# A change to a kernel

A Trainium2 kernel in raw Bass for eight cores. Each change is traced through the code before it is run; then its result is given, and at the end why.

## The inputs

From the reference program:

~~~python
D_MODEL = 1024
BATCH = 1
SEQ = 1024
DEPTH = 1
CHUNK = 64
Q_BLOCK = 128
HEAD_DIM = 64
NORM_EPS = 1e-6
DA_HEADS = 4
DA_QK_WIDTH = DA_HEADS * 2 * HEAD_DIM
DA_V_WIDTH = DA_HEADS * 2 * HEAD_DIM
SW_HEADS = 8
SW_KV_HEADS = 2
SW_WINDOW = 128
SW_PREV_CHUNKS = SW_WINDOW // CHUNK - 1
SW_Q_WIDTH = SW_HEADS * HEAD_DIM
SW_KV_WIDTH = SW_KV_HEADS * HEAD_DIM
SSM_INNER = D_MODEL
SSM_HEAD_DIM = 64
SSM_HEADS = SSM_INNER // SSM_HEAD_DIM
SSM_GROUPS = 2
SSM_STATE = 128
SSM_CONV = 4
SSM_CONV_DIM = SSM_INNER + 2 * SSM_GROUPS * SSM_STATE
MLP_HIDDEN = 4 * D_MODEL
N_BRANCHES = 3
IN_SPLITS = (DA_QK_WIDTH, DA_QK_WIDTH, DA_V_WIDTH,
             SW_Q_WIDTH, SW_KV_WIDTH, SW_KV_WIDTH,
             SSM_INNER, SSM_CONV_DIM, SSM_HEADS,
             N_BRANCHES * D_MODEL)
D_IN_PROJ = sum(IN_SPLITS)
BRANCH_WIDTHS = (DA_V_WIDTH, SW_Q_WIDTH, SSM_INNER)
BRANCH_IN = sum(BRANCH_WIDTHS)
N_ALIBI_HEADS = SW_HEADS + DA_HEADS
SW_SLOPES = ALIBI_SLOPES[:SW_HEADS]
~~~

The reference program's inputs, by name, type and shape, before any split over the cores:

~~~text
x: float32 [1, 1024, 1024]
c: float32 [1, 1024]
ada_w: float32 [1, 1024, 6144]
ada_b: float32 [1, 6144]
norm_mix_g: float32 [1, 1024]
w_in: float32 [1, 1024, 7952]
da_lambda_q1: float32 [1, 64]
da_lambda_k1: float32 [1, 64]
da_lambda_q2: float32 [1, 64]
da_lambda_k2: float32 [1, 64]
da_subln_g: float32 [1, 128]
sw_sinks: float32 [1, 8]
ssm_conv_w: float32 [1, 4, 1536]
ssm_conv_b: float32 [1, 1536]
ssm_dt_bias: float32 [1, 16]
ssm_A_log: float32 [1, 16]
ssm_D: float32 [1, 16]
ssm_norm_g: float32 [1, 1024]
w_branch: float32 [1, 2048, 1024]
w_out: float32 [1, 1024, 1024]
norm_mlp_g: float32 [1, 1024]
w_mlp1: float32 [1, 1024, 4096]
w_mlp2: float32 [1, 4096, 1024]
final_norm_g: float32 [1024]
~~~

## The kernel

This version passes the check below. Parts that the changes do not touch are left out, as marked.

~~~python
from contextlib import ExitStack
import numpy as np
import concourse.bass as bass
from concourse import mybir
F32 = mybir.dt.float32
F32R = mybir.dt.float32r
ALU = mybir.AluOpType
ACT = mybir.ActivationFunctionType
AX = mybir.AxisListType
CORES = 8
P = 128
T = 1024
D = 1024
KT = D // P
NB = T // P
OWN = T - P
HALF = 512
# ... lines 18 to 22 left out
GROUPS = 2
GH = 8
HEADS = GROUPS * GH
# ... lines 26 to 72 left out
ADA_SUMS = [(s, h) for s in range(2, 6) for h in range(2)]
# ... lines 74 to 77 left out
MIX_GROUPS = 4
ADA_AFTER = {"conv1": 4, "conv2": 3, "conv3": 4, "conv4": 3, "conv5": 4, "conv6": 3, "conv7": 3, "C": 2, "conv8": 3, "conv9": 3}
# ... lines 80 to 97 left out
C_SUBLN = C_D + HEADS
C_DTB = C_SUBLN + 1
C_ALOG = C_DTB + HEADS
C_SINK = C_ALOG + HEADS
C_VALID = C_SINK + SW_HEADS
C_C = C_VALID + NB
C_ALL = C_C + KT
K_ID, K_TRI, K_LOW, K_SUM, K_SEL, K_ALL = 0, P, 2 * P, 3 * P, 3 * P + HEADS, 3 * P + HEADS + 1
# ... lines 106 to 114 left out
def build(nc, x_in, x_own_in, mix_in, ada_in, w_in, dt_in, par_in, con_in, da_tab, sw_tab, lam_in, fin_in, out):
    with ExitStack() as ctx:
        def sb(name, shape, dt=F32):
            return ctx.enter_context(nc.sbuf_tensor(name, shape, dt))
        h_hi = sb("h_hi", [P, KT, T], F32R)
        h_lo = sb("h_lo", [P, KT, T], F32R)
        raw = sb("raw", [P, RAW, D])
        w_hi = sb("w_hi", [P, SPLIT, D], F32R)
        w_lo = sb("w_lo", [P, SPLIT, D], F32R)
        area = sb("area", [P, 8, T])
        ring = sb("ring", [P, ADA_RING, T])
        maps = sb("maps", [P, 3, T])
        ybuf = sb("ybuf", [P, T])
        xtok = sb("xtok", [P, T])
        swb = sb("swb", [P, T])
        bias = sb("bias", [P, T])
        qda = sb("qda", [P, DA_HEADS * P])
        b_own = sb("b_own", [P, GROUPS * P])
        c_own = sb("c_own", [P, GROUPS * P])
        con = sb("con", [P, K_ALL])
        par = sb("par", [P, C_ALL])
# ... lines 136 to 142 stand in the diff
        a_da = sb("a_da", [P, 1])
        rms = sb("rms", [P, 6, KT])
        lam = sb("lam", [P, 8])
        exp_a = sb("exp_a", [P, HEADS])
        negsink = sb("negsink", [P, SW_HEADS])
        mx = sb("mx", [P, 4])
        mxp = sb("mxp", [P, 4])
        sm = sb("sm", [P, 2])
        rc = sb("rc", [P, 2])
        swm = sb("swm", [P, 6, SW_HEADS])
        sums = sb("sums", [P, 8])
# ... lines 154 to 160 stand in the diff
        dtm = maps[:, 2, :].rearrange("p (n x) -> p n x", n=8)
        ssm_state = bias
        tok, xd, btok = (2, 3), (4, 5), (6, 7)
        raw_units = [raw[:, n] for n in range(RAW)] + [area[:, 0], area[:, 1], area[:, 2], swb[:], maps[:, 0], maps[:, 1]]
        residual_rows, gate_mix_rows, gate_mlp_rows = area[:, 6, :], area[:, 7, :], ybuf[:]
        softmax_map = [ring[:, 0], maps[:, 0], maps[:, 1], maps[:, 2]]
        branch_gate = {"c": ring[:, 1], "b": ring[:, 2], "a": ring[:, 3]}
        maps_turned = [ybuf, swb, bias, xtok]
        acc = [ctx.enter_context(nc.psum_tensor(f"acc{i}", [P, T], F32)) for i in range(2)]
        tr = ctx.enter_context(nc.psum_tensor("tr", [P, T], F32))
# ... lines 171 to 177 stand in the diff
            mix_in0 mix_in1 mix_in2 mix_in3 mix_in4 mix_in5 mix_in6 mix_in7 raw_in0 raw_in1 raw_in2 raw_in3
# ... lines 179 to 186 stand in the diff
            sw_scored sw_biased sw_negmax sw_exped sw_weighted sw_turned sw_turned_sb sw_out sw_copied
            scored biased negmax exped weighted da_turned da_turned_sb pv_done
            o_clipped o_sq o_root o_rooted o_ready
            o_hi_c o_hi_b o_hi_a merged merged_turned merged_hi merged_lo
            x1_ready x1_sq x1_ms x1_root x1_norm x1_turned x2_full x2_full_dve x2_hi x2_lo
            hid_ready hid_turned hid_hi hid_lo f_ready f_sq f_ms f_root f_gained f_inverted f_out f_out_act""".split():
            S[name] = ctx.enter_context(nc.semaphore(name))
# ... lines 194 to 228 left out
        def _(sp):
            def mix_piece(q):
                if q >= MIX_BUFFERS:
                    sp.wait_ge(S["mix_fed"], q - MIX_BUFFERS + 1)
                sp.dma_start(mix_buffers[q % MIX_BUFFERS], mix_in[q]).then_inc(mix_s[q % MIX_BUFFERS], 16)
            def ada_piece(p):
                slot = p % ADA_RING
                if p < ADA_RING:
                    sp.wait_ge(S["mix_fed"], MIX_PIECES - ADA_RING + p + 1)
                elif slot == ADA_PIECES - 1:
                    sp.wait_ge(S["ada_cols"], p // ADA_PIECES)
                else:
                    sp.wait_ge(S["ada_step"], p - ADA_RING + 2)
                sp.dma_start(ring[:, slot, :], ada_in[p]).then_inc(ada_s[slot], 16)
            sp.dma_start(par[:], par_in).then_inc(S["par_in"], 16)
            for k in range(KT):
# ... lines 245 to 253 stand in the diff
                sp.wait_ge(S["mix_fed"], MIX_PIECES - MIX_BUFFERS + n + 1)
                sp.dma_start(raw_unit(n), w_in[n]).then_inc(raw_loaded(n)[0], 16)
            sp.wait_ge(S["x_scaled"], KT)
            sp.dma_start(maps[:, 0:2, :].rearrange("p a t -> p (a t)"), sw_tab).then_inc(S["sw_tab_in"], 16)
            piece = 0
            due = {LAST_UNIT[name] + RAW + SPLIT - 1: count for name, count in ADA_AFTER.items()}
            for n in range(RAW, N_UNITS):
                if raw_before(n) is not None:
                    sp.wait_ge(*lo_ready(raw_before(n)))
                else:
                    sp.wait_ge(*((S["scored"], 2), (S["scored"], 4), (S["scored"], 6), (S["pv_done"], 2),
                                 (S["da_turned"], 2), (S["da_turned"], 3))[RAW_SLOT[n] - RAW])
                sp.dma_start(raw_unit(n), w_in[n]).then_inc(raw_loaded(n)[0], 16)
# ... lines 267 to 269 left out
            sp.wait_ge(S["f_out"], 1)
            sp.dma_start(out[:, HALF:T], area[:, 3, HALF:T]).then_inc(S["out_saved"], 16)
            sp.wait_ge(S["out_saved"], 32)
        @block.gpsimd
        def _(pool):
            def lo(n):
                pool.wait_ge(S["hi_ready"], n + 1)
                pool.tensor_tensor(w_lo[:, n % SPLIT], raw_unit(n), w_hi[:, n % SPLIT].bitcast(F32), ALU.subtract
                                   ).then_inc(S["lo_pool"], 1)
            for n in range(2, N_UNITS):
                if lo_on_pool(n):
                    lo(n)
        @block.tensor
        def _(pe):
# ... lines 284 to 289 left out
            def columns_job(name, where, moving_ready=None, ks=range(KT)):
                if ks[0] == 0:
                    buffer_free(name)
                for i, n in enumerate(UNITS_OF[name]):
                    split_ready(n)
                    at, start, stop = where(i)
                    pieces = [(c, min(c + HALF, stop)) for c in range(start, stop, HALF)]
                    for k in ks:
                        if moving_ready is not None:
                            moving_ready(k)
                        w = slice(k * P, (k + 1) * P)
                        for t, (wt, h) in enumerate(((w_hi, h_hi), (w_hi, h_lo), (w_lo, h_hi))):
                            for a, z in pieces:
                                mm = pe.matmul(result(name)[:, at + a - start:at + z - start], wt[:, n % SPLIT, w], h[:, k, a:z],
                                               start=k == 0 and t == 0, stop=k == KT - 1 and t == 2)
                    if ks[-1] == KT - 1:
                        mm.then_inc(S["unit_done"], 1)
            def rows_job(name, tile_of, first=0, tile_ready=None, part=None):
# ... lines 308 to 310 left out
                for i in part or range(len(units)):
                    n = units[i]
                    split_ready(n)
                    for kk in range(2):
# ... lines 315 to 317 left out
                        w = slice(kk * HALF, (kk + 1) * HALF)
                        for t, (x, wt) in enumerate(((h_hi, w_hi), (h_hi, w_lo), (h_lo, w_hi))):
# ... lines 320 to 322 left out
            def ada_columns(n, dst):
                pe.wait_ge(S["ada_sum"], ADA_PIECES * (n + 1))
                for j in range(4):
                    at = HALF + j * P
                    mm = pe.matmul(dst[:, j:j + 1], ring[:, ADA_RING - 1, at:at + P], ones[:, 0:1], start=True, stop=True)
                mm.then_inc(S["ada_cols"], 1)
            def ada_rest(n):
                section, half = ADA_SUMS[n]
                at = section * KT + half * 4
                ada_columns(n, ms[:, at:at + 4])
            def mix_rows(j):
                for t in range(2):
                    q, at = 2 * j + t, (j % 2) * 2 * P + t * P
                    pe.wait_ge(mix_s[q % MIX_BUFFERS], 16 * (q // MIX_BUFFERS) + 16)
                    for k in range(KT):
                        g = 32 * (k % MIX_GROUPS)
                        mm = pe.matmul(st[g:g + 32, at:at + P], c_sb[:, k:k + 1].to_broadcast([P, 32]),
                                       mix_buffers[q % MIX_BUFFERS][:, k * P:(k + 1) * P],
                                       start=k < MIX_GROUPS, stop=k >= KT - MIX_GROUPS, tile_position=(0, g))
                    mm.then_inc(S["mix_fed"], 1)
            def mix_turn(j):
                pe.wait_ge(S["mix_rows"], j + 1)
                if j:
                    pe.wait_ge(S["mix_taken"], j)
                for t in range(2):
                    at = (j % 4) * 2 * P + t * P
# ... lines 349 to 368 stand in the diff
            def turn(i):
                pe.wait_ge(*freed(f"conv{i}"))
                if i:
                    pe.wait_ge(S["tok_ready"], i)
                for c in range(NB):
                    mm = pe.transpose(tr[:, c * P:(c + 1) * P], area[:, i % 2, c * P:(c + 1) * P], id_)
                mm.then_inc(S["turned"], 1)
            def state(i):
# ... lines 377 to 380 left out
                    pe.wait_ge(S["decay_ready"], 1)
                if i == 4:
                    pe.wait_ge(S["state_saved"], 1)
                for c in range(NB - 1):
                    blk = slice(c * P, (c + 1) * P)
                    mm = pe.matmul(st[:, (i % 4) * P:(i % 4 + 1) * P], area[:, btok[g], blk], area[:, xd[i % 2], blk],
                                   start=c == 0, stop=c == NB - 2)
# ... lines 388 to 418 stand in the diff
            ada_rest(0)
            turn(0)
            columns_job("conv3", whole, None, first_half)
            pe.wait_ge(S["dt_ready"], 1)
            last = (NB - 1) * HEADS
            decays = dtm[:, 0, :]
            pe.matmul(st[:, P:P + last], low, decays[:, 0:last], start=True, stop=False)
            for c in range(NB - 2, 0, -1):
                pe.matmul(st[:, P:P + c * HEADS].rearrange("p (c h) -> p c h", h=HEADS), ones[:],
                          decays[:, c * HEADS:(c + 1) * HEADS].unsqueeze(1).to_broadcast([P, c, HEADS]),
                          start=False, stop=c == 1)
            pe.matmul(st[:, 2 * P:2 * P + HEADS], tri, decays[:, last:last + HEADS], start=True, stop=True
                      ).then_inc(S["cs_ready"], 1)
            columns_job("conv3", whole, None, second_half)
# ... lines 433 to 435 left out
            columns_job("conv4", whole)
# ... lines 437 to 439 left out
            columns_job("conv5", whole)
# ... lines 441 to 446 left out
            columns_job("conv6", whole)
            ada_rest(3)
            state(3)
            columns_job("conv7", whole)
            ada_rest(4)
            turn(6)
            columns_job("C", lambda i: (i * CW, OWN - TAPS, T))
            turn(7)
            state(4)
            columns_job("conv8", whole)
            ada_rest(5)
            state(5)
            columns_job("conv9", whole)
# ... lines 460 to 467 left out
            for c in range(2):
                for k in range(KT):
                    n, w = UNITS_OF["swkv"][k // 4], slice((k % 4) * 2 * P, (k % 4 + 1) * 2 * P)
                    for t, (x, wt) in enumerate(((h_hi, w_hi), (h_hi, w_lo), (h_lo, w_hi))):
# ... lines 472 to 620 left out
            def both(hi, lo, count):
                pe.wait_ge(S[hi], count)
                pe.wait_ge(S[lo], count)
# ... lines 624 to 691 left out
            def hidden_turn(j):
# ... lines 693 to 698 left out
                for i in range(4):
                    at = (j % 2) * HALF + i * P
                    mm = pe.transpose(tr[:, at:at + P], ring[:, 0, at:at + P], id_)
# ... lines 702 to 714 left out
        def _(act):
            split = [0]
            def hi(n):
# ... lines 718 to 720 left out
                act.activation(w_hi[:, n % SPLIT], raw_unit(n), ACT.Copy).then_inc(S["hi_ready"], 1)
# ... lines 722 to 730 left out
            def root(dst, src, width, signal):
                act.activation(dst, src, ACT.Sqrt, bias=eps[:, 0:1], scale=1.0 / width).then_inc(signal, 1)
            act.wait_ge(S["ready"], 2)
            act.activation(sums[:, 0:1], eps[:, 0:1], ACT.Sqrt).then_inc(S["root_loaded"], 1)
            def root_of_sum(dst, second, squared, first_ready, signal):
                act.wait_ge(*squared)
                act.wait_ge(*first_ready)
                act.activation(dst, second, ACT.Sqrt, bias=sums[:, 2:3], scale=1.0 / D).then_inc(signal, 1)
            for k in range(KT):
# ... lines 740 to 746 stand in the diff
                    act.wait_ge(S["mix_cols"], j - 3)
                act.activation(xtok[:, (j % 4) * 2 * P:(j % 4 + 1) * 2 * P], st[:, (j % 2) * 2 * P:(j % 2 + 1) * 2 * P], ACT.Copy
                               ).then_inc(S["mix_rows"], 1)
# ... lines 750 to 770 stand in the diff
                window_hi(k)
            next_hi()
            next_hi()
            def conv_par(i, n):
                at = C_CONV + i * (TAPS + 1) + n
                return par[:, at:at + 1]
            def tap(i):
# ... lines 778 to 783 stand in the diff
                    act.wait_ge(S["b_own_ready"], i - 1)
                act.activation(area[:, i % 2, :], result(name)[:], ACT.Identity, bias=conv_par(i, 4), scale=conv_par(i, 3)
                               ).then_inc(S["tap_done"], 1)
            def silu(i):
                act.wait_ge(S["turned"], i + 1)
                if i < GROUPS:
                    act.activation(area[:, btok[i], :], tr[:], ACT.Silu).then_inc(S["tok_ready"], 1)
                else:
# ... lines 792 to 794 left out
                    act.activation(area[:, tok[j % 2], 0:OWN], tr[:, 0:OWN], ACT.Silu)
                    act.activation(xtok[:, j * P:(j + 1) * P], tr[:, OWN:T], ACT.Silu).then_inc(S["tok_ready"], 1)
            def own_b(g):
                act.wait_ge(*freed(f"conv{g}"))
                act.activation(b_own[:, g * P:(g + 1) * P], area[:, g, OWN:T], ACT.Silu).then_inc(S["b_own_ready"], 1)
            def save_state(g):
                act.wait_ge(S["state_done"], 4 * g + 4)
# ... lines 802 to 809 stand in the diff
            act.activation(dtm[:, 2, :], dtm[:, 1, :], ACT.Exp, scale=-1.0)
            act.activation(exp_a[:], par[:, C_ALOG:C_ALOG + HEADS], ACT.Exp).then_inc(S["dt_exp"], 1)
            own_b(0)
            own_b(1)
            tap(2)
            silu(0)
            act.wait_ge(S["cs_ready"], 1)
            last = (NB - 1) * HEADS
            act.activation(dtm[:, 5, 0:last], st[:, P:P + last], ACT.Exp)
            act.activation(dtm[:, 6, 0:HEADS], st[:, 2 * P:2 * P + HEADS], ACT.Exp).then_inc(S["cs_exps"], 1)
# ... lines 820 to 822 left out
            take("z0", ybuf[:, 0:HALF], HALF, ACT.Silu)
# ... lines 824 to 828 left out
            take("z1", ybuf[:, HALF:T], HALF, ACT.Silu)
# ... lines 830 to 836 left out
            for g in range(GROUPS):
                act.activation(c_own[:, g * P:(g + 1) * P], result("C")[:, g * CW + TAPS:(g + 1) * CW], ACT.Identity,
                               bias=conv_par(10 + g, 4), scale=conv_par(10 + g, 3)).then_inc(S["c_tapped"], 1)
# ... lines 840 to 847 left out
            take("swq", qda[:], HALF, ACT.Copy)
# ... lines 849 to 853 left out
            act.activation(blocks_of(area[:, 1, HALF:HALF + 2 * P]), rows[:, :, 0:P], ACT.Copy)
            act.activation(blocks_of(swb[:, HALF + 2 * P:T]), rows[:, :, P:2 * P], ACT.Copy).then_inc(freed("swkv")[0], 1)
            take("q", area[:, 1, 0:HALF], HALF, ACT.Copy)
            save_state(1)
            def decay_within(g):
                act.wait_ge(S["l_masked"], g + 1)
                for r in range(GH):
                    h = g * GH + r
                    tile = area[:, 4 + g, r * P:(r + 1) * P]
                    last = act.activation(tile, tile, ACT.Exp, bias=dtm[:, 6, HEADS + h:HEADS + h + 1])
                last.then_inc(S["l_exp"], 1)
            decay_within(0)
            take("turn_swqk", swb[:, 0:HALF + 2 * P], HALF + 2 * P, ACT.Copy)
            take("k0", area[:, 0, :], T, ACT.Copy)
            decay_within(1)
            take("turn_q", qda[:], HALF, ACT.Copy)
            def gate(b, h):
                take(f"gate_{b}{h}", branch_gate[b][:, h * HALF:(h + 1) * HALF], HALF, ACT.Sigmoid)
            act.wait_ge(S["ada_cols"], len(ADA_SUMS))
# ... lines 873 to 879 left out
            for g in range(GROUPS):
                cols = slice(g * HALF, (g + 1) * HALF)
                act.activation(area[:, 6, cols], ybuf[:, cols], ACT.Square, accum_out=sums[:, g:g + 1]).then_inc(S["y_sq"], 1)
            act.wait_ge(S["y_sq"], GROUPS)
            root(sums[:, 2:4], sums[:, 0:2], HALF, S["y_root"])
            act.dma_start(bias[:], da_tab[0]).then_inc(S["da_tab_in"], 16)
# ... lines 886 to 893 left out
            def sw_piece(r):
                act.wait_ge(S["sw_turned"], r + 1)
                act.activation(area[:, 6 + r, :], tr[:], ACT.Copy).then_inc(S["sw_turned_sb"], 1)
# ... lines 897 to 905 left out
            def da_exp(h):
                for m in range(2):
# ... lines 908 to 910 left out
                    act.activation(p, p, ACT.Exp, bias=mx[:, col:col + 1], accum_out=sm[:, m:m + 1]).then_inc(S["exped"], 1)
                if h + 1 < DA_HEADS:
                    act.dma_start(bias[:], da_tab[h + 1]).then_inc(S["da_tab_in"], 16)
            def values(j):
                take(f"v{j}", area[:, 4 + j, :], T, ACT.Copy)
            def turned_map(h):
                act.wait_ge(S["da_turned"], h + 1)
                act.activation(maps_turned[h][:], tr[:], ACT.Copy).then_inc(S["da_turned_sb"], 1)
# ... lines 919 to 926 left out
            act.activation(swb[:, 0:HALF], st0, ACT.Copy).then_inc(S["sw_copied"], 1)
# ... lines 928 to 945 left out
            act.activation(sums[:, 0:1], eps[:, 0:1], ACT.Sqrt).then_inc(S["root_loaded"], 1)
# ... lines 947 to 949 left out
            act.activation(bias[:, 0:HALF], xtok[:, 0:HALF], ACT.Square).then_inc(S["o_sq"], 1)
            act.activation(bias[:, HALF:T], xtok[:, HALF:T], ACT.Square, scale=2.0 ** -30).then_inc(S["o_sq"], 1)
# ... lines 952 to 961 left out
            for h in range(2):
                tiles, cols = slice(4 * h, 4 * h + 4), slice(h * HALF, (h + 1) * HALF)
                act.wait_ge(S["merged_turned"], h + 1)
                act.activation(h_hi[:, tiles, 2 * P:3 * P], four(tr[:, cols]), ACT.Copy).then_inc(S["merged_hi"], 1)
# ... lines 966 to 970 left out
            for h in range(2):
                cols = slice(h * HALF, (h + 1) * HALF)
                hi_to("out0", 6 + h)
                act.wait_ge(S["x1_ready"], h + 1)
                act.activation(bias[:, cols], residual_rows[:, cols], ACT.Square, accum_out=sums[:, 6 + h:7 + h]).then_inc(S["x1_sq"], 1)
            root_of_sum(sums[:, 3:4], sums[:, 7:8], (S["x1_sq"], 2), (S["x1_ms"], 1), S["x1_root"])
            hi_to("out1")
            take("rows_mlp", gate_mlp_rows, T, ACT.Copy)
            def x2_hi(n):
                act.wait_ge(*((S["x2_full_dve"], 1), freed("turn_x1"), (S["x2_full"], 1), (S["x2_full"], 2))[n])
                act.activation(h_hi[:, 2 * n:2 * n + 2, 3 * P:4 * P],
                               area[:, 5, n * 2 * P:(n + 1) * 2 * P].rearrange("p (a c) -> p a c", a=2), ACT.Copy
                               ).then_inc(S["x2_hi"], 1)
            for n in range(2):
                x2_hi(n)
                act.wait_ge(S["x1_turned"], 2)
                for k in (4 + 2 * n, 5 + 2 * n):
                    blk = slice(k * P, (k + 1) * P)
                    step = act.activation(area[:, 5, blk], result("turn_x1")[:, blk], ACT.Identity, bias=mod[:, 24 + k:25 + k],
# ... lines 990 to 993 left out
            def hidden_hi(j):
                act.wait_ge(S["hid_turned"], j + 1)
                act.activation(h_hi[:, j, HALF:T], tr[:, (j % 2) * HALF:(j % 2 + 1) * HALF], ACT.Copy).then_inc(S["hid_hi"], 1)
# ... lines 997 to 1004 left out
            act.wait_ge(S["root_loaded"], 2)
            for h in range(2):
                cols = slice(h * HALF, (h + 1) * HALF)
                act.wait_ge(S["f_ready"], h + 1)
                act.activation(bias[:, cols], residual_rows[:, cols], ACT.Square, accum_out=sums[:, h:h + 1]).then_inc(S["f_sq"], 1)
# ... lines 1010 to 1012 left out
            act.activation(first, first, ACT.Identity, scale=sums[:, 4:5]).then_inc(S["f_out_act"], 1)
# ... lines 1014 to 1016 left out
        def _(dve):
            own = Steps(dve, S["dve_own"])
            tt, stt, ts = dve.tensor_tensor, dve.scalar_tensor_tensor, dve.tensor_scalar
            split = [0]
            last = (NB - 1) * HEADS
            of = lambda ap, n: ap.rearrange("p (a b) -> p a b", b=n)
            def lo(n):
                dve.wait_ge(S["hi_ready"], n + 1)
                tt(w_lo[:, n % SPLIT], raw_unit(n), w_hi[:, n % SPLIT].bitcast(F32), ALU.subtract
                   ).then_inc(S["lo_dve"], 1)
            def lo_to(name, done=None):
                stop = min((LAST_UNIT[name] + 1 if done is None else UNITS_OF[name][0] + done) + SPLIT - 1, N_UNITS)
                for n in range(split[0], stop):
                    if not lo_on_pool(n):
                        lo(n)
                split[0] = max(split[0], stop)
            dve.memset(ones[:], 1.0).then_inc(S["ready"], 1)
            dve.memset(eps[:], EPS).then_inc(S["ready"], 1)
# ... lines 1035 to 1054 stand in the diff
            dve.wait_ge(S["con_in"], 16)
            own.mark(ts(negmask[:], tri, -1.0, -NEG, ALU.add, ALU.mult))
            summed = [0]
            def ada_sum(piece, loaded, i, before, start=0):
                first, second = piece[:, 0:HALF], piece[:, HALF:T]
                dve.wait_ge(*loaded)
                if i == start:
                    ts(first, first, c_sb[:, 2 * i:2 * i + 1], None, ALU.mult).then_inc(S["ada_step"], 1)
                else:
                    dve.wait_ge(S["ada_sum"], summed[0])
                    stt(out=first, in0=first, scalar=c_sb[:, 2 * i:2 * i + 1], in1=before[:, HALF:T],
                        op0=ALU.mult, op1=ALU.add).then_inc(S["ada_step"], 1)
                dve.wait_ge(S["ada_step"], summed[0] + 1)
                stt(out=second, in0=second, scalar=c_sb[:, 2 * i + 1:2 * i + 2], in1=first, op0=ALU.mult, op1=ALU.add
                    ).then_inc(S["ada_sum"], 1)
                summed[0] += 1
            def ada_piece(p):
                slot = p % ADA_RING
                ada_sum(ring[:, slot], (ada_s[slot], 16 * (p // ADA_RING) + 16), p % ADA_PIECES, ring[:, (p - 1) % ADA_RING])
# ... lines 1074 to 1078 left out
            def mix_gain(j):
                tiles = lambda ap: ap.rearrange("p (a b) -> p a b", a=2)[:, :, j:j + 1]
                dve.wait_ge(S["mix_cols"], j + 1)
                tt(tiles(mod[:, 0:2 * KT]), tiles(mix_columns), tiles(par[:, C_ADAB:C_ADAB + 2 * KT]), ALU.add
                   ).then_inc(S["mix_taken"], 1)
                dve.wait_ge(S["mix_taken"], j + 1)
                stt(out=a_mix[:, j:j + 1], in0=mod[:, KT + j:KT + j + 1], scalar=1.0, in1=par[:, C_GMIX + j:C_GMIX + j + 1],
                    op0=ALU.add, op1=ALU.mult).then_inc(S["mix_gain"], 1)
            def x_scaled(k):
                dve.wait_ge(S["mix_gain"], k + 1)
                stt(out=area[:, k, :], in0=area[:, k, :], scalar=a_mix[:, k:k + 1], in1=rstd, op0=ALU.mult, op1=ALU.mult
                    ).then_inc(S["x_scaled"], 1)
            def h_low(k):
# ... lines 1092 to 1103 stand in the diff
                mix_gain(k)
                x_scaled(k)
                h_low(k)
            split[0] = 2
            dve.wait_ge(S["lam_in"], 16)
            for q in range(2):
                v = ybuf[:, 2 * q * HD:2 * (q + 1) * HD]
                dve.tensor_tensor_reduce(ybuf[:, (4 + q) * HD:(5 + q) * HD], v[:, 0:HD], v[:, HD:2 * HD], 1.0, 0.0,
                                         ALU.mult, ALU.add, lam[:, q:q + 1]).then_inc(S["lam_dots"], 1)
# ... lines 1113 to 1115 left out
            def conv(i):
# ... lines 1117 to 1120 left out
                tt(edge, edge, valid[:, 0:NB - 1].unsqueeze(2).to_broadcast([P, NB - 1, TAPS - 1]), ALU.mult
                   ).then_inc(S["edge_done"], 1)
                dve.wait_ge(S["tap_done"], i + 1)
                for s in range(1, TAPS):
                    step = stt(out=dst[:, s:T], in0=psum[:, 0:T - s], scalar=conv_par(i, TAPS - 1 - s), in1=dst[:, s:T],
                               op0=ALU.mult, op1=ALU.add)
# ... lines 1127 to 1130 left out
            def dt_x(j):
# ... lines 1132 to 1135 left out
                weight = of(dtm[:, 5, 0:last], HEADS)[:, :, 2 * j:2 * j + 2]
                tt(heads(area[:, xd[j % 2], 0:OWN]), heads(area[:, tok[j % 2], 0:OWN]),
                   weight.unsqueeze(3).to_broadcast([P, NB - 1, 2, HD]), ALU.mult).then_inc(S["xd_ready"], 1)
            conv(0)
            conv(1)
            ada_after("conv1")
            heads = lambda ap: of(ap, HEADS)
            dve.wait_ge(S["dt_done"], 1)
            own.mark(tt(heads(dtm[:, 3, :]), heads(st[:, 0:P]),
                        par[:, C_DTB:C_DTB + HEADS].unsqueeze(1).to_broadcast([P, NB, HEADS]), ALU.add))
# ... lines 1146 to 1148 left out
            dve.wait_ge(S["lam_exps"], 1)
            own.mark(tt(lam[:, 4:5], lam[:, 3:4], lam[:, 2:3], ALU.subtract))
            own.settle()
            own.mark(ts(lam[:, 5:6], lam[:, 4:5], -LAM_INIT, None, ALU.add))
            dve.wait_ge(S["dt_exp"], 1)
            e_, s_, s2, q_ = (dtm[:, n, :] for n in (2, 4, 6, 7))
            own.mark(ts(q_, e_, 2.0, None, ALU.add))
# ... lines 1156 to 1163 left out
            for odd in (13, 11, 9, 7, 5, 3):
                own.settle()
                own.mark(stt(out=q_, in0=q_, scalar=1.0 / odd, in1=s2, op0=ALU.add, op1=ALU.mult))
# ... lines 1167 to 1181 left out
            ts(dtm[:, 6, HEADS:2 * HEADS], st[:, 2 * P:2 * P + HEADS], -1.0, None, ALU.mult).then_inc(S["decay_ready"], 1)
# ... lines 1183 to 1228 left out
            dve.wait_ge(S["ada_cols"], len(ADA_SUMS))
# ... lines 1230 to 1238 left out
            def weigh_decays(g):
                dve.wait_ge(S["l_exp"], g + 1)
                dve.wait_ge(S["g_ready"], 1)
                tt(of(area[:, 4 + g, :], P), of(area[:, 4 + g, :], P),
                   ms[:, g * P:(g + 1) * P].unsqueeze(1).to_broadcast([P, GH, P]), ALU.mult).then_inc(S["m_ready"], 1)
            def gather_y(g):
# ... lines 1245 to 1251 left out
                tt(y, y, tr[:, cols], ALU.add).then_inc(S["y_part"], 1)
# ... lines 1253 to 1255 left out
                tt(ybuf[:, cols], ybuf[:, cols], y, ALU.mult).then_inc(S["y_gated"], 1)
# ... lines 1257 to 1270 left out
            for g in range(GROUPS):
                cols = slice(g * HALF, (g + 1) * HALF)
                ts(ybuf[:, cols], ybuf[:, cols], sums[:, 4 + g:5 + g], None, ALU.mult).then_inc(S["y_ready"], 1)
            def sw_soften(r):
# ... lines 1275 to 1277 left out
                tt(maps[:, r, :], (tr, st)[r][:], maps[:, r, :], ALU.add).then_inc(S["sw_biased"], 1)
# ... lines 1279 to 1284 left out
                tt(swm[:, 2, now], swm[:, 1, now], negsink[:, now], ALU.subtract).then_inc(S["sw_negmax"], 1)
# ... lines 1286 to 1379 left out
            tt(s1, few, sq2, ALU.add).then_inc(S["o_root"], 1)
# ... lines 1381 to 1390 left out
            stt(out=h_lo[:, 0:2, 0:2 * P], in0=pairs(result("turn_da")[:, 0:HALF]), scalar=a_da[:, 0:1],
                in1=h_hi[:, 0:2, 0:2 * P].bitcast(F32), op0=ALU.mult, op1=ALU.subtract).then_inc(freed("turn_da")[0], 1)
# ... lines 1393 to 1404 left out
            def residual(name, h, gate_rows, spare, signal):
# ... lines 1406 to 1409 left out
                tt(residual_rows[:, cols], residual_rows[:, cols], spare[:, cols], ALU.add).then_inc(signal, 1)
            dve.wait_ge(*freed("rows_mix"))
            dve.wait_ge(S["x_own_in"], 16)
            def first_mean(sum_, squared, signal):
                dve.wait_ge(squared, 1)
                ts(sums[:, 2:3], sum_, 1.0 / D, EPS, ALU.mult, ALU.add).then_inc(signal, 1)
# ... lines 1416 to 1419 left out
            residual("out1", 1, gate_mix_rows, maps[:, 2, :], S["x1_ready"])
# ... lines 1421 to 1423 left out
            for h in range(2):
                cols = slice(h * HALF, (h + 1) * HALF)
                ts(area[:, 4, cols], residual_rows[:, cols], sums[:, 5:6], None, ALU.mult).then_inc(S["x1_norm"], 1)
            dve.wait_ge(S["x1_turned"], 1)
            for k in range(4):
                blk = slice(k * P, (k + 1) * P)
                step = ts(area[:, 5, blk], result("turn_x1")[:, blk], a_mlp[:, k:k + 1], mod[:, 24 + k:25 + k], ALU.mult, ALU.add)
                if k % 2:
                    step.then_inc(S["x2_full_dve"] if k == 1 else freed("turn_x1")[0], 1)
            for n in range(4):
                tiles = slice(2 * n, 2 * n + 2)
# ... lines 1435 to 1437 left out
                tt(h_lo[:, tiles, 3 * P:4 * P], pairs(area[:, 5, n * 2 * P:(n + 1) * 2 * P]),
                   h_hi[:, tiles, 3 * P:4 * P].bitcast(F32), ALU.subtract).then_inc(S["x2_lo"], 1)
            def hidden_lo(j):
                dve.wait_ge(S["hid_hi"], j + 1)
                tt(h_lo[:, j, HALF:T], tr[:, (j % 2) * HALF:(j % 2 + 1) * HALF], h_hi[:, j, HALF:T].bitcast(F32), ALU.subtract
                   ).then_inc(S["hid_lo"], 1)
            for j in range(8):
                name, cols = f"up{j}", slice((j % 2) * HALF, (j % 2 + 1) * HALF)
# ... lines 1446 to 1454 left out
            residual("down0", 0, gate_mlp_rows, maps[:, 2, :], S["f_ready"])
# ... lines 1456 to 1460 left out
            residual("down1", 1, gate_mlp_rows, maps[:, 2, :], S["f_ready"])
# ... lines 1462 to 1467 left out
def blocks(w):
    k, m = w.shape
    return w.reshape(k // P, P, m // P, P).transpose(2, 1, 0, 3).reshape(m // P, P, (k // P) * P)
def panels(w):
    k, m = w.shape
    return w.reshape(k // (2 * P), 2, P, m).transpose(0, 2, 1, 3).reshape(k // (2 * P), P, 2 * m)
def halves(w):
    return [panels(w[:, h * HALF:(h + 1) * HALF]) for h in range(w.shape[1] // HALF)]
def shape_constants(core):
    n = SW_HEADS + DA_HEADS
    slopes = np.exp2(-8.0 * np.arange(1, n + 1) / n).astype(np.float32)
    con = np.zeros((P, K_ALL), np.float32)
    con[:, K_ID:K_ID + P] = np.eye(P, dtype=np.float32)
# ... lines 1481 to 1487 stand in the diff
    ok = (x // 64 >= p // 64 + 1) & (x // 64 <= p // 64 + 2) & (x + OWN - P >= first)
    dist = np.abs(P + p - x).astype(np.float32)
    sw = np.zeros((P, SW_HEADS, 2 * P), np.float32)
    for i, head in enumerate(SW_ORDER):
        sw[:, i] = np.where(ok, -slopes[head] / np.float32(SCALE) * dist, np.float32(NEG))
    x = np.arange(T)[None, :]
    ok = ((x - OWN) // 64 <= p // 64) & (x >= first)
    dist = np.abs(p - (x - OWN)).astype(np.float32)
    da = np.stack([np.where(ok, -slopes[SW_HEADS + h] / np.float32(SCALE) * dist, np.float32(NEG))
                   for h in range(DA_HEADS)]).astype(np.float32)
    valid = np.broadcast_to((np.arange(NB)[None, :] * P >= first).astype(np.float32), (P, NB))
    return con, da, sw.reshape(P, SW_HEADS * 2 * P), valid
def kernel(**inputs):
    import concourse.bacc as bacc
    from concourse.bass_utils import run_bass_kernel_spmd as run
    a = {k: np.asarray(v) for k, v in inputs.items()}
    cols = lambda v: v.reshape(-1, P).T
# ... lines 1505 to 1512 left out
    w_dt = w[:, at:at + HEADS]
    gates = dict(zip("abc", (w[:, at + HEADS + D * i:at + HEADS + D * (i + 1)] for i in range(3))))
    pair = lambda v, ax: np.concatenate([np.take(v, range(64 * h, 64 * h + 64), ax) for j in range(4) for h in (j, j + 4)], ax)
# ... lines 1516 to 1518 left out
    def put(name, parts):
        for i, part in enumerate(parts):
# ... lines 1521 to 1524 left out
    put("swkv", sw_kv.reshape(2, 4, P, 2 * P).transpose(0, 2, 1, 3).reshape(2, P, 8 * P))
# ... lines 1526 to 1536 left out
    for j, part in enumerate(halves(a["w_mlp1"][0])):
        put(f"up{j}", part)
    stream = np.stack([by_unit[u] for u in UNITS])
    conv = np.concatenate([a["ssm_conv_w"][0], a["ssm_conv_b"]], 0).T.reshape(CONV_BLOCKS, P, TAPS + 1)
    conv = conv[[8, 9, 0, 1, 2, 3, 4, 5, 6, 7, 10, 11]]
    every = lambda v: np.broadcast_to(v.reshape(1, -1), (P, v.size))
    lam_v = np.concatenate([every(a[f"da_lambda_{n}"][0]) for n in ("q1", "k1", "q2", "k2")], 1)
    ada = a["ada_w"][0]
    ada_rest = np.concatenate([panels(ada[:, s * D + h * HALF:s * D + (h + 1) * HALF]) for s, h in ADA_SUMS])
    by_cols = lambda s, j: ada[:, s * D + j * P:s * D + (j + 1) * P].reshape(KT, P, P).transpose(1, 0, 2).reshape(P, D)
    mix = np.stack([by_cols(s, j) for j in range(KT) for s in range(2)])
    shared = {
# ... lines 1549 to 1555 stand in the diff
    x = a["x"][0]
    maps = []
    for core in range(CORES):
        con, da_tab, sw_tab, valid = shape_constants(core)
        window = np.concatenate([np.zeros((T - (core + 1) * P, D), x.dtype), x[:(core + 1) * P]], 0)
        par = np.concatenate([
            cols(a["norm_mix_g"][0]), cols(a["norm_mlp_g"][0]), cols(a["ssm_norm_g"][0]), cols(a["ada_b"][0]),
            conv.transpose(1, 0, 2).reshape(P, CONV_BLOCKS * (TAPS + 1)), every(a["ssm_D"][0]), cols(a["da_subln_g"][0]),
            every(a["ssm_dt_bias"][0]), every(a["ssm_A_log"][0]), every(a["sw_sinks"][0][SW_ORDER]), valid,
            cols(a["c"][0])], 1)
        mine = {"x_t": window.T.reshape(KT, P, T), "x_own": x[core * P:(core + 1) * P], "params": par,
                "constants": con, "da_bias": da_tab, "sw_bias": sw_tab}
        maps.append({k: np.ascontiguousarray(v) for k, v in {**mine, **shared}.items()})
    nc = bacc.Bacc("TRN2", target_bir_lowering=False, num_devices=CORES)
    names = ("x_t", "x_own", "mix_pieces", "ada_pieces", "w_stream", "w_dt", "params", "constants", "da_bias", "sw_bias",
             "lambda_vectors", "final_g")
    aps = [nc.dram_tensor(n, maps[0][n].shape, F32, kind="ExternalInput").ap() for n in names]
    out = nc.dram_tensor("out", [P, D], F32, kind="ExternalOutput").ap()
    build(nc, *aps, out)
    r = run(nc, maps, core_ids=list(range(CORES)))
    return np.concatenate([r.results[core]["out"] for core in range(CORES)], 0)[None]
~~~

## The check

Each version is built for the chip and then run in the instruction-level simulator with its race detector on. The run must end, and the outputs must be finite and agree with the reference within bounds. A version can fail by a data race, a semaphore race, a deadlock, NaN or inf, wrong values, a read of memory that it has not written, or a refusal by the build. The simulator fills memory that was never written with NaN and refuses most reads of bytes that still belong to an earlier tile. The race detector takes semaphore waits and drains, with what follows from them, as order. Queue order serves between TensorE's matmuls and transposes, except in the row-tile case below; on another engine it does not order a compute instruction's write after an earlier compute instruction's read, whatever the distance. It also counts as data races, when nothing orders them, two engines on one PSUM bank and 32-partition quadrant, reads included; two matmuls from different row tiles of one tiling mode into one bank and quadrant; and two Pool instructions in which different Q7 cores both read or both write the same 16 partitions, the cores being counted from each operand's start partition. A wait on an engine's compute instruction covers its earlier compute instructions. Most reads of SBUF or PSUM bytes last written under another tensor's name are refused, padding included.

## Change 1, to the kernel above

~~~diff
--- before.py
+++ after.py
@@ -136,7 +136,7 @@
         negmask = sb("negmask", [P, P])
         ones = sb("ones", [P, P])
         eps = sb("eps", [P, 1])
-        w_dt = sb("w_dt_parts", [P, KT, 2, HEADS], F32R)
+        dt_shift = sb("dt_shift", [P, 1])
         mod = sb("mod", [P, MODS])
         a_mix = sb("a_mix", [P, KT])
         a_mlp = sb("a_mlp", [P, KT])
@@ -154,7 +154,7 @@
         id_ = con[:, K_ID:K_ID + P]
         tri = con[:, K_TRI:K_TRI + P]
         low = con[:, K_LOW:K_LOW + P]
-        sum_parts = con[0:2 * HEADS, K_SUM:K_SUM + HEADS]
+        sum_parts = con[:, K_SUM:K_SUM + HEADS]
         group_rows = con[:, K_SEL:K_SEL + 1]
         c_sb = par[:, C_C:C_C + KT]
         valid = par[:, C_VALID:C_VALID + NB]
@@ -171,7 +171,9 @@
         st = ctx.enter_context(nc.psum_tensor("st", [P, T], F32))
         st0, ms = st[:, 0:HALF], st[:, HALF:T]
         mix_columns = ms[:, MODS:MODS + 2 * KT]
-        rstd = maps[:, 0, :]
+        rstd = tr[:]
+        w_dt = ybuf[:, HALF:HALF + 2 * KT * HEADS].rearrange("p (k h) -> p k h", k=KT)
+        dt_shift_sum = st[:, HALF - 1:HALF]
         mix_buffers = [swb[:], bias[:], raw[:, 2], raw[:, 3]] + [ring[:, n] for n in range(ADA_RING)]
         S = {}
         for name in """par_in con_in lam_in wdt_in x_in0 x_in1 x_in2 x_in3 x_in4 x_in5 x_in6 x_in7
@@ -179,8 +181,8 @@
             raw_in4 raw_in5 raw_in6 raw_in7 raw_in8 raw_in9
             ada_in0 ada_in1 ada_in2 ada_in3 sw_tab_in da_tab_in x_own_in fin_in out_saved
             hi_ready lo_pool lo_dve unit_done v_done turn_done acc_free0 acc_free1
-            dve_own ready lam_dots lam_exps sq_ready sq_used ms_ready ms_taken root_ready root_inverted root_spread rstd_ready x_scaled root_loaded
-            ada_step ada_sum ada_cols mix_fed mix_rows mix_cols mix_taken mix_gain h_hi_ready h_low wdt_split dt_summed dt_saved
+            dve_own ready lam_dots lam_exps sq_ready sq_used ms_taken root_ready root_inverted root_spread x_scaled root_loaded
+            ada_step ada_sum ada_cols mix_fed mix_rows mix_cols mix_taken mix_gain h_hi_ready h_low dt_summed dt_shift_taken dt_saved
             edge_done tap_done b_own_ready turned tok_ready xd_ready state_done state_saved
             dt_done dt_abs dt_exp dt_ready cs_ready cs_exps decay_ready c_ready c_tapped xdo_ready
             csb_ready l_masked l_exp m_ready g_ready ydiag_done yoff_done y_part y_gated y_sq y_root y_ready mod_rest
@@ -245,9 +247,9 @@
                 sp.dma_start(area[:, k, :], x_in[k]).then_inc(x_in_s[k], 16)
             sp.dma_start(con[:], con_in).then_inc(S["con_in"], 16)
             sp.dma_start(ybuf[:, 0:4 * HD], lam_in).then_inc(S["lam_in"], 16)
-            sp.dma_start(ybuf[:, HALF:HALF + KT * HEADS], dt_in).then_inc(S["wdt_in"], 16)
+            sp.dma_start(ybuf[:, HALF:HALF + 2 * KT * HEADS], dt_in).then_inc(S["wdt_in"], 16)
             for q in range(MIX_PIECES):
-                if q in (0, 4):
+                if q in (2, 6):
                     sp.dma_start(raw_unit(q // 4), w_in[q // 4]).then_inc(raw_loaded(q // 4)[0], 16)
                 mix_piece(q)
             for n in (2, 3):
@@ -349,20 +351,21 @@
                     mm = pe.matmul(mix_columns[:, t * KT + j:t * KT + j + 1], xtok[:, at:at + P], group_rows, start=True, stop=True)
                 mm.then_inc(S["mix_cols"], 1)
             pe.wait_ge(S["ready"], 2)
-            pe.wait_ge(S["sq_used"], KT)
-            for c in range(NB):
-                mm = pe.matmul(ms[:, c:c + 1], maps[:, 2, c * P:(c + 1) * P], ones[:, 0:1], start=True, stop=True)
-            mm.then_inc(S["ms_ready"], 1)
-            pe.wait_ge(S["par_in"], 16)
-            mix_rows(0)
+            for k in range(KT):
+                pe.wait_ge(S["sq_ready"], k + 1)
+                for c in range(NB):
+                    mm = pe.matmul(ms[:, c:c + 1], maps[:, 1 + k % 2, c * P:(c + 1) * P], ones[:, 0:1],
+                                   start=k == 0 and c == 0, stop=k == KT - 1 and c == NB - 1)
+                mm.then_inc(S["sq_used"], 1)
             pe.wait_ge(S["root_inverted"], 1)
             pe.wait_ge(S["con_in"], 16)
             for c in range(NB):
                 mm = pe.matmul(tr[:, c * P:(c + 1) * P], rms[:, 2, c:c + 1].to_broadcast([P, P]), id_, start=True, stop=True)
-                if c % 4 == 3:
-                    mm.then_inc(S["root_spread"], 1)
+            mm.then_inc(S["root_spread"], 1)
+            pe.wait_ge(S["par_in"], 16)
+            mix_rows(0)
+            mix_rows(1)
             mix_turn(0)
-            mix_rows(1)
             mix_turn(1)
             def window_ready(k):
                 pe.wait_ge(S["h_low"], k + 1)
@@ -388,31 +391,41 @@
                 mm.then_inc(S["state_done"], 1)
             def whole(i):
                 return 0, 0, T
-            def dt_window(ks):
-                if ks[0] == 0:
-                    pe.wait_ge(S["rstd_ready"], 2)
-                    pe.wait_ge(S["wdt_split"], 2)
-                for k in ks:
-                    for t, x in enumerate((h_hi, h_lo)):
-                        for a in (0, HALF):
-                            mm = pe.matmul(tr[0:2 * HEADS, a:a + HALF], w_dt[:, k].rearrange("p a h -> p (a h)"),
-                                           x[:, k, a:a + HALF], start=k == 0 and t == 0, stop=k == KT - 1 and t == 1)
-                if ks[-1] == KT - 1:
-                    mm.then_inc(S["dt_summed"], 1)
+            def dt_part(b):
+                pe.wait_ge(S["x_scaled"], KT)
+                pe.wait_ge(S["wdt_in"], 16)
+                for a in (0, HALF):
+                    for i in range(MIX_GROUPS):
+                        k, g = b * MIX_GROUPS + i, 32 * i
+                        mm = pe.matmul(tr[g:g + 32, a:a + HALF], w_dt[:, k, :], area[:, k, a:a + HALF],
+                                       start=b == 0, stop=b == 1, tile_position=(0, g))
+                mm.then_inc(S["dt_summed"], 1)
+            def dt_shifts():
+                pe.wait_ge(S["mix_rows"], KT)
+                pe.wait_ge(S["mix_taken"], KT)
+                for k in range(KT):
+                    g = 32 * (k % MIX_GROUPS)
+                    pe.matmul(dt_shift_sum[g:g + 32], w_dt[:, k, :], mod[:, k:k + 1],
+                              start=k < MIX_GROUPS, stop=k >= KT - MIX_GROUPS, tile_position=(0, g))
             first_half, second_half = range(0, KT // 2), range(KT // 2, KT)
             for k in range(KT):
                 if k + 2 < KT:
                     mix_rows(k + 2)
+                if k == KT - 1:
+                    dt_part(0)
                 columns_job("conv0", whole, window_ready, range(k, k + 1))
                 if k + 2 < KT:
                     mix_turn(k + 2)
-                columns_job("conv1", whole, None, range(k, k + 1))
-                dt_window(range(k, k + 1))
+                if k >= 2:
+                    columns_job("conv1", whole, None, range(k - 2, k - 1))
+            columns_job("conv1", whole, None, range(KT - 2, KT))
+            dt_shifts()
+            dt_part(1)
             columns_job("conv2", whole, None, first_half)
             pe.wait_ge(S["con_in"], 16)
             pe.wait_ge(S["dt_saved"], 1)
             for c in range(NB):
-                mm = pe.matmul(st[:, c * HEADS:(c + 1) * HEADS], area[0:2 * HEADS, 4, c * P:(c + 1) * P], sum_parts,
+                mm = pe.matmul(st[:, c * HEADS:(c + 1) * HEADS], area[:, 4, c * P:(c + 1) * P], sum_parts,
                                start=True, stop=True)
             mm.then_inc(S["dt_done"], 1)
             columns_job("conv2", whole, None, second_half)
@@ -740,7 +753,7 @@
                 act.wait_ge(x_in_s[k], 16)
                 if k >= 2:
                     act.wait_ge(S["sq_used"], k - 1)
-                act.activation(maps[:, k % 2, :], area[:, k, :], ACT.Square).then_inc(S["sq_ready"], 1)
+                act.activation(maps[:, 1 + k % 2, :], area[:, k, :], ACT.Square).then_inc(S["sq_ready"], 1)
             def mix_taken(j):
                 act.wait_ge(S["mix_fed"], 2 * j + 2)
                 if j >= 4:
@@ -750,21 +763,16 @@
             def next_hi():
                 hi(split[0])
                 split[0] += 1
-            next_hi()
             act.wait_ge(S["ms_taken"], 1)
             root(rms[:, 1, :], rms[:, 0, :], D, S["root_ready"])
             mix_taken(0)
-            act.wait_ge(S["sq_used"], KT)
-            for n in range(2):
-                half = slice(n * HALF, (n + 1) * HALF)
-                act.wait_ge(S["root_spread"], n + 1)
-                act.activation(rstd[:, half], tr[:, half], ACT.Copy).then_inc(S["rstd_ready"], 1)
             def window_hi(k):
                 act.wait_ge(S["x_scaled"], k + 1)
                 act.activation(h_hi[:, k, :], area[:, k, :], ACT.Identity, bias=mod[:, k:k + 1]).then_inc(S["h_hi_ready"], 1)
             mix_taken(1)
             next_hi()
             window_hi(0)
+            next_hi()
             window_hi(1)
             for k in range(2, KT):
                 mix_taken(k)
@@ -778,6 +786,8 @@
                 name = f"conv{i}"
                 hi_to(name)
                 act.wait_ge(S["edge_done"], i + 1 if i < 8 else i + 2)
+                if i == 0:
+                    act.wait_ge(S["dt_summed"], 1)
                 if i >= 2:
                     act.wait_ge(S["turned"], i - 1)
                 if i in (2, 3):
@@ -802,8 +812,10 @@
                 act.activation(ssm_state[:, g * HALF:(g + 1) * HALF], st0, ACT.Copy).then_inc(S["state_saved"], 1)
             tap(0)
             tap(1)
-            act.wait_ge(S["dt_summed"], 1)
-            act.activation(area[0:2 * HEADS, 4, :], tr[0:2 * HEADS, :], ACT.Copy).then_inc(S["dt_saved"], 1)
+            act.wait_ge(S["dt_summed"], 2)
+            act.activation(dt_shift[:], dt_shift_sum, ACT.Copy).then_inc(S["dt_shift_taken"], 1)
+            act.wait_ge(S["dt_shift_taken"], 1)
+            act.activation(area[:, 4, :], tr[:], ACT.Identity, bias=dt_shift[:, 0:1]).then_inc(S["dt_saved"], 1)
             act.wait_ge(S["lam_dots"], 2)
             act.activation(lam[:, 2:4], lam[:, 0:2], ACT.Exp).then_inc(S["lam_exps"], 1)
             act.wait_ge(S["dt_abs"], 1)
@@ -1035,20 +1047,7 @@
             dve.wait_ge(S["par_in"], 16)
             own.mark(ts(a_da[:], par[:, C_SUBLN:C_SUBLN + 1], DA_OUT, None, ALU.mult))
             own.mark(ts(negsink[:], par[:, C_SINK:C_SINK + SW_HEADS], -1.0, None, ALU.mult))
-            for k in range(KT):
-                dve.wait_ge(S["sq_ready"], k + 1)
-                if k == 0:
-                    dve.tensor_copy(maps[:, 2, :], maps[:, 0, :]).then_inc(S["sq_used"], 1)
-                else:
-                    dve.wait_ge(S["sq_used"], k)
-                    tt(maps[:, 2, :], maps[:, 2, :], maps[:, k % 2, :], ALU.add).then_inc(S["sq_used"], 1)
-            dve.wait_ge(S["wdt_in"], 16)
-            raw_dt = ybuf[:, HALF:HALF + KT * HEADS].rearrange("p (k h) -> p k h", k=KT)
-            dve.tensor_copy(w_dt[:, :, 0, :], raw_dt).then_inc(S["wdt_split"], 1)
-            dve.wait_ge(S["wdt_split"], 1)
-            tt(w_dt[:, :, 1, :], raw_dt, w_dt[:, :, 0, :].bitcast(F32), ALU.subtract).then_inc(S["wdt_split"], 1)
-            lo(0)
-            dve.wait_ge(S["ms_ready"], 1)
+            dve.wait_ge(S["sq_used"], KT)
             dve.tensor_copy(rms[:, 0, :], ms[:, 0:NB]).then_inc(S["ms_taken"], 1)
             dve.wait_ge(S["root_ready"], 1)
             dve.reciprocal(rms[:, 2, :], rms[:, 1, :]).then_inc(S["root_inverted"], 1)
@@ -1092,12 +1091,13 @@
                 dve.wait_ge(S["h_hi_ready"], k + 1)
                 stt(out=h_lo[:, k, :], in0=area[:, k, :], scalar=mod[:, k:k + 1], in1=h_hi[:, k, :].bitcast(F32),
                     op0=ALU.add, op1=ALU.subtract).then_inc(S["h_low"], 1)
+            dve.wait_ge(S["root_spread"], 1)
             mix_gain(0)
+            x_scaled(0)
             mix_gain(1)
-            dve.wait_ge(S["rstd_ready"], 2)
-            x_scaled(0)
+            lo(0)
+            h_low(0)
             x_scaled(1)
-            h_low(0)
             lo(1)
             h_low(1)
             for k in range(2, KT):
@@ -1481,7 +1481,8 @@
     con[:, K_TRI:K_TRI + P] = np.triu(np.ones((P, P), np.float32))
     con[:, K_LOW:K_LOW + P] = np.tril(np.ones((P, P), np.float32), -1)
     con[::32, K_SEL] = 1.0
-    con[0:2 * HEADS, K_SUM:K_SUM + HEADS] = np.tile(np.eye(HEADS, dtype=np.float32), (2, 1))
+    for g in range(MIX_GROUPS):
+        con[32 * g:32 * g + HEADS, K_SUM:K_SUM + HEADS] = np.eye(HEADS, dtype=np.float32)
     first = (CORES - 1 - core) * P
     p = np.arange(P)[:, None]
     x = np.arange(2 * P)[None, :]
@@ -1549,7 +1550,7 @@
         "mix_pieces": mix,
         "ada_pieces": ada_rest,
         "w_stream": stream,
-        "w_dt": w_dt.reshape(KT, P, HEADS).transpose(1, 0, 2).reshape(P, KT * HEADS),
+        "w_dt": np.tile(w_dt.reshape(KT, P, 1, HEADS), (1, 1, 2, 1)).transpose(1, 0, 2, 3).reshape(P, 2 * KT * HEADS),
         "lambda_vectors": lam_v,
         "final_g": every(a["final_norm_g"]),
     }
~~~

### Trace

1. Hunks in order.
 - Allocation: the `w_dt_parts` tile goes; `dt_shift` [P,1] comes.
 - `sum_parts` takes all 128 rows of `con`.
 - `rstd` becomes `tr[:]`, `w_dt` a view of `ybuf` 512..767, `dt_shift_sum` column 511 of `st`.
 - Semaphores: `ms_ready`, `rstd_ready`, `wdt_split` go; `dt_shift_taken` comes.
 - SP: `dt_in` load twice as wide; raw units 0 and 1 issued at q = 2 and 6.
 - PE: the square sum becomes matmuls into `ms[:, 0:8]`; root spread before `mix_rows(0)`; `mix_rows(1)` before `mix_turn(0)`.
 - PE: `dt_part`, `dt_shifts` replace `dt_window`; conv1 lags two steps.
 - ACT: squares to `maps[:, 1 + k % 2]`; rstd copy removed; `tap(0)` waits on `dt_summed`; dt copied with a bias.
 - DVE: square sum and w_dt split removed; order of `lo(0)`, `x_scaled`, `h_low` changed.
 - Host: `K_SUM` rows and `w_dt` layout.

2. Allocation and `ybuf`. The `lam_in` load covers 0..255, the lambda products columns 256..383, `w_dt` 512..767: disjoint. `dt_part` waits `wdt_in` 16 and 2·8·16 = 256 columns are loaded. `take("z1", ybuf[:, HALF:T]...)` comes after a PE job that follows `dt_part(1)`. This closes.

3. Square sum. Is an accumulation over eight columns with one `start` right? At k = 0, c = 0 the start clears the bits of the whole `ms` bank in all four quadrants. Columns 1..7 at k = 0 then find clear bits and overwrite; k = 1..7 add. The Trainium skill's PSUM page states exactly this: a matmul without `first_mm` adds where the bit is set and overwrites where it is clear. ACT at k = 2 rewrites `maps[:, 1]` after `sq_used` 1, which follows the k = 0 matmuls; at k = 7 it waits for 6. DVE reads `ms` after `sq_used` 8, when all matmuls are complete. Correct.

4. `rstd` in PSUM. `root_spread` increments once, after c = 7; DVE waits for 1. `x_scaled` has one PSUM input, which VectorE allows. The next PE writer of `tr` is `dt_part(0)`, which waits `x_scaled` 8. No engine touches `tr` between. Closed by `pe.wait_ge(S["x_scaled"], KT)`.

5. Order of the first mix trips. Old PE order: rows(0), spread, turn(0), rows(1), turn(1). New order: `mix_rows(0)`, `mix_rows(1)`, `mix_turn(0)`, `mix_turn(1)`.
 `mix_rows(j)` writes `st[g:g + 32, at:at + P]` with `at = (j % 2) * 2 * P + t * P`: j = 0 gives columns 0..255, j = 1 gives 256..511. A bank holds 512 fp32, so both lie in bank 0 of `st`, and both cover the four quadrants.
 The reader is ACT `mix_taken(0)`: `act.wait_ge(S["mix_fed"], 2 * j + 2)` is a wait for 2, then `act.activation(xtok[...], st[:, 0:256], ACT.Copy)` increments `mix_rows`.
 Can PE write bank 0 while ACT reads it? `mix_fed` is 2 once the t = 1 piece of rows(0) completes. ACT, which issued the root earlier and PE needed its result through `root_inverted`, then starts the copy. PE's next instruction group is rows(1); its waits are only `mix_s[2]` >= 16 and `mix_s[3]` >= 16, the piece DMAs, which need no ACT progress because q < MIX_BUFFERS issues freely. The buffer count is 4 + ADA_RING, above 4.
 The line that formerly ordered them was `pe.wait_ge(S["mix_rows"], j + 1)` in `mix_turn(0)`; it now stands after rows(1). Neither engine's access is ordered against the other's. The columns are disjoint, but the PSUM page says collisions go by bank and quadrant and that a different address in the same bank still collides.

6. Do the later trips share this? In the loop, `mix_rows(k + 2)` at k = 0 follows `mix_turn(1)`, which waits `mix_rows` 2, so copy 1 is complete; at k = 3 rows(5) follows turn(4), waiting `mix_rows` 5. At k = 5 rows(7) follows turn(6). Those are serial. Only the pair rows(1) against copy 0 is open.

7. `dt_part`. Part 0 reads area 0..3, part 1 area 4..7. `tap(0)` writes area 0 and waits `dt_summed` 1; `tap(1)` follows on ACT. `area[:, 4]` is written after `dt_summed` 2. Each output is 32 partitions at column tile g, K = 128, so one row tile; no row-tile collision. Part 0 starts and part 1 accumulates, in quadrants and banks of `tr` that no matmul between writes in the printed lines. ACT reads `tr` only after part 1.

8. `dt_shifts`. It waits `mix_rows` 8 and `mix_taken` 8, so bank 0 of `st` is idle and `mod[:, 0:8]` is written. Start for k < 4, add for k = 4..7, each in its own quadrant. ACT reads column 511 after `dt_summed` 2, which covers earlier PE matmuls; the copy waits on `dt_shift_taken` before using the bias. The next PE write there waits `dt_saved`. Closes.

9. Values. Each quadrant holds 16 heads twice; `K_SUM` picks rows 32g..32g+15, so four partial sums add, each with its own shift part. The sum is the old projection. Fine.

10. DVE and ACT order. `lo(0)` waits `hi_ready` 1, issued by `next_hi()` after `mix_taken(1)`, which needs `mix_fed` 4 from rows(1). `h_low(0)` waits `window_hi(0)`, which needs `x_scaled(0)`, issued earlier. `lo(1)` waits the second `next_hi`, after `window_hi(0)`. No cycle appears. `sw_tab` into `maps[:, 0:2]` follows `x_scaled` 8, past all squares.

11. Weighing. One fault stands: PE `mix_rows(1)` and ACT's copy of rows 0 on bank 0 of `st`, with no wait between. It is at the start, and a detector of unordered accesses needs no lucky timing. The forecast is a PSUM bank conflict counted as a data race.

Verdict before the run: it fails with a data race (chance of passing: 4 in 100).

### Result

The version failed with a data race.

~~~text
PsumBankConflict: PSUM bank conflict (core 0): Activation READ(st) and the earlier PE WRITE(st) both use PSUM bank 6, partitions 0-31, and nothing orders them: the earlier instruction is PE instruction #101 and engine Activation is only synchronized with PE instructions through #88.
Prior Instruction I-729 :  PE Matmult out=[dt.float32@st_set+384:[[1024, 32], [1, 128]]] in=[dt.float32@raw_set+3584:[[4096, 128], [1, 128]], dt.float32@par_set+201:[[205, 128], [0, 32]]] start_tensor_calc=False stop_tensor_calc=True tile_size=(128, 32) tile_position=(0, 0) 
Current Instruction I-3680 : ACT Activation wait:S[mix_fed]>=2 out=[dt.float32@xtok_set:[[1024, 128], [1, 256]]] in=[dt.float32@st_set:[[1024, 128], [1, 256]], 0, 1, 0] func=ActivationFunctionType.Copy  update:S[mix_rows]++1
~~~

## Trying a fix

Step 5 found this fault. PE #101 at `st_set+384`, reading `raw_set+3584`, is k = 4 of the t = 1 piece of `mix_rows(1)`; I-3680 is `mix_taken(0)`. ACT's `mix_fed` wait for 2 covers PE only through #88. `mix_turn(0)` must again stand before `mix_rows(1)`.

~~~diff
--- before.py
+++ after.py
@@ -365,6 +365,6 @@
             pe.wait_ge(S["par_in"], 16)
             mix_rows(0)
+            mix_turn(0)
             mix_rows(1)
-            mix_turn(0)
             mix_turn(1)
             def window_ready(k):
~~~

The `mix_rows` wait for 1 in `mix_turn(0)` now holds PE until ACT's copy of `st[:, 0:256]` is complete, so the bank is free for `mix_rows(1)`. ACT reaches that copy with only `mix_fed` 2 outstanding, so no cycle arises, and no semaphore count changes. The later trips were already serial. What remains is a second fault in the new dt projection or shift path that the early stop hid; the counts there close, so passing is likely. Chance of passing: 88 in 100.

The patched version passed the check.

The run confirms that the restored order closes the race and that no second fault stops the check; the patched version was not run on a chip. The patch cures the fault and gives up one part of the change: the issue of `mix_rows(1)` ahead of `mix_turn(0)`, and with it the overlap with ACT's first copy. No other printed place needs mending. The other hunks passed together, not each alone.

## Why change 1 failed

The rule that decides the case goes by bank and quadrant, not by column; it stands on the Trainium skill's PSUM page and in the check's message. Before the change, `pe.wait_ge(S["mix_rows"], j + 1)` in `mix_turn(0)`, placed ahead of `mix_rows(1)`, protected these lines.

On a chip. Not run there, but harm is possible: the page reports `PSUM_COLLISION` and wrong read data when a PE write overlaps a read in one bank and quadrant.

The trace in hindsight. The forecast was right. Step 5 decided it, and its shared bank and displaced wait hold. Step 6, that only this pair was open, agrees with the patched version, where the rest of the change stands. The pass also supports, for the simulator only, the accumulation of step 3, `rstd` in PSUM, `dt_part`, `dt_shifts` and the waits of step 10. Step 2's account of `take("z1", ...)` and step 4's "No engine touches `tr` between" rested partly on left-out lines, such as where `result(name)` lies.

To carry over. When a TensorE step that writes a PSUM bank is moved ahead of another step, check whether the step it overtook held the only wait for another engine's read or write of that bank in the same quadrants; disjoint columns do not help.
